# A change to a kernel

A Trainium2 kernel in Tile. Each change is traced through the code before it is run; then its result is given, and at the end why.

## The inputs

From the reference program:

~~~python
D_MODEL = 1024
BATCH = 1
SEQ = 512
DEPTH = 2
N_MIXERS = 2
N_A = (DEPTH + 1) // 2
N_B = DEPTH // 2
MLA_HEADS = 16
MLA_Q_RANK = 512
MLA_KV_RANK = 256
MLA_NOPE = 64
MLA_ROPE = 32
MLA_V = 64
MLA_IN = MLA_Q_RANK + MLA_KV_RANK + MLA_ROPE
DSA_HEADS = 16
DSA_KV_HEADS = 4
DSA_GROUP = DSA_HEADS // DSA_KV_HEADS
DSA_HEAD_DIM = 64
IDX_HEADS = 8
IDX_DIM = 64
TOPK_MAX = 256
DSA_IN = (DSA_HEADS * DSA_HEAD_DIM + 2 * DSA_KV_HEADS * DSA_HEAD_DIM
          + IDX_HEADS * IDX_DIM + IDX_DIM + IDX_HEADS)
MEM_LEN = 256
XA_HEADS = 4
XA_HEAD_DIM = D_MODEL // XA_HEADS
FFN_HIDDEN = -(-8 * D_MODEL // (3 * 256)) * 256
REL_BUCKETS = 32
REL_MAX_DIST = 128
Q_BLOCK = 128
ROPE_BASE = 10000.0
LN_EPS = 1e-5
RMS_EPS = 1e-6
ALPHA = (2 * DEPTH) ** 0.25
BETA = (8 * DEPTH) ** -0.25
kernel_name = "hybrid_mla_dsa_deepnorm_block"
gather_rows = jax.vmap(lambda table, idx: table[idx])
_drawn_inputs = setup_inputs
def setup_inputs(seed: int = 0) -> dict:
    key = jax.random.key(seed)
    ks = jax.random.split(key, 24)
    f32 = jnp.float32
    def w(k, shape, fan_in, scale=1.0):
        return jax.random.normal(k, shape, f32) * (fan_in ** -0.5) * scale
    x = jax.random.normal(ks[0], (BATCH, SEQ, D_MODEL), f32)
    mem = jax.random.normal(ks[1], (BATCH, MEM_LEN, D_MODEL), f32)
    offset = jax.random.randint(ks[2], (BATCH, 1), 0, 1024, dtype=jnp.int32)
    positions = (offset + jnp.arange(SEQ, dtype=jnp.int32)[None, :]).astype(jnp.int32)
    rel_bias = jax.random.normal(ks[3], (REL_BUCKETS, DSA_HEADS), f32) * 0.5
    return {
        "x": x,
        "mem": mem,
        "positions": positions,
        "rel_bias": rel_bias,
        "mla_w_in": w(ks[4], (N_A, D_MODEL, MLA_IN), D_MODEL),
        "mla_q_norm": 1.0 + 0.01 * jax.random.normal(ks[5], (N_A, MLA_Q_RANK), f32),
        "mla_w_uq": w(ks[6], (N_A, MLA_Q_RANK, MLA_HEADS * (MLA_NOPE + MLA_ROPE)), MLA_Q_RANK),
        "mla_kv_norm": 1.0 + 0.01 * jax.random.normal(ks[7], (N_A, MLA_KV_RANK), f32),
        "mla_w_ukv": w(ks[8], (N_A, MLA_KV_RANK, MLA_HEADS * (MLA_NOPE + MLA_V)), MLA_KV_RANK),
        "mla_w_o": w(ks[9], (N_A, MLA_HEADS * MLA_V, D_MODEL), MLA_HEADS * MLA_V, BETA),
        "dsa_w_in": w(ks[10], (N_B, D_MODEL, DSA_IN), D_MODEL),
        "dsa_w_o": w(ks[11], (N_B, DSA_HEADS * DSA_HEAD_DIM, D_MODEL), DSA_HEADS * DSA_HEAD_DIM, BETA),
        "xa_w_q": w(ks[12], (DEPTH, D_MODEL, D_MODEL), D_MODEL),
        "xa_w_kv": w(ks[13], (DEPTH, D_MODEL, 2 * D_MODEL), D_MODEL),
        "xa_w_o": w(ks[14], (DEPTH, D_MODEL, D_MODEL), D_MODEL, BETA),
        "ffn_w_in": w(ks[15], (DEPTH, D_MODEL, 2 * FFN_HIDDEN), D_MODEL),
        "ffn_w_down": w(ks[16], (DEPTH, FFN_HIDDEN, D_MODEL), FFN_HIDDEN, BETA),
        "ln_g": 1.0 + 0.01 * jax.random.normal(ks[17], (DEPTH, 3, D_MODEL), f32),
        "ln_b": 0.01 * jax.random.normal(ks[18], (DEPTH, 3, D_MODEL), f32),
    }
def setup_inputs(seed=0):
    import zlib
    import numpy as np
    out = dict(_drawn_inputs(seed))
    spreads = {}
    factors = {'mla_q_norm': 8.0, 'mla_kv_norm': 8.0}
    for name, (base, spread) in spreads.items():
        noise = np.random.default_rng([zlib.crc32(name.encode()), seed]).standard_normal(out[name].shape)
        drawn = base * np.exp(spread * noise) if base else spread * noise
        out[name] = __import__('jax').numpy.asarray(drawn.astype(out[name].dtype))
    for name, factor in factors.items():
        out[name] = (out[name] * factor).astype(out[name].dtype)
    return out
~~~

## The kernel

This version passes the check below. Parts that the changes do not touch are left out, as marked.

~~~python
import math
from contextlib import ExitStack
import numpy as np
import concourse.bass as bass
import concourse.tile as tile
from concourse import mybir
from concourse.masks import make_identity
from concourse._compat import with_exitstack
F32 = mybir.dt.float32
FR = mybir.dt.float32r
I32 = mybir.dt.int32
AF = mybir.ActivationFunctionType
ALU = mybir.AluOpType
AX = mybir.AxisListType
PSUM = bass.MemoryType.PSUM
DRAM = bass.MemoryType.DRAM
P = 128
S = 512
D = 1024
NT = S // P
NK = D // P
MEM = 256
FFN = 2816
NJ = FFN // P
FFN_GROUPS = ((0, 2), (2, 6), (6, 10), (10, 14), (14, 18), (18, 22))
NG = len(FFN_GROUPS) - 2
F0 = FFN_GROUPS[0][1] * P
FS = FFN_GROUPS[-1][0] * P
ALPHA = 4.0 ** 0.25
LN_EPS = 1e-5
RMS_EPS = 1e-6
BIG = 2.0 ** 100
TOPK = 128
GW = 640
WARM = 8
NV = 256 + 8 + 64
NC0 = 256 + 32 + 16
INV_FREQ = [1.0, 0.5623413324356079, 0.3162277638912201, 0.17782793939113617,
            0.10000000149011612, 0.05623413249850273, 0.03162277489900589, 0.017782794311642647,
            0.009999999776482582, 0.005623413249850273, 0.003162277629598975, 0.0017782794311642647,
            0.0010000000474974513, 0.000562341301701963, 0.0003162277571391314, 0.00017782794020604342]
BUCKET_LO = [0, 1, 2, 3, 4, 5, 6, 7, 8, 9, 10, 11, 12, 13, 14, 15, 16, 19, 21, 24, 27, 31, 35, 40,
             46, 52, 59, 67, 77, 87, 99, 113]
def _constants():
    c = np.zeros((P, 8), np.float32)
    r = np.arange(P)
    c[:, 0] = np.array(INV_FREQ, np.float32)[r % 16]
    sw = (r >= 64) & (r % 32 < 16)
    c[sw, 0] *= -1.0
    c[:64, 1] = 0.25
    c[:64, 2] = np.pi / 2
    lo = np.array(BUCKET_LO, np.float32)
    hi = np.concatenate([lo[1:], [np.float32(3e38)]])
    lo[0] = -3e38
    c[:, 3] = lo[r % 32]
    c[:, 4] = hi[r % 32]
    d = 511.0 - np.arange(GW)
    oh = ((d[None] >= lo[:, None]) & (d[None] < hi[:, None])).astype(np.float32)
    return c, oh
@with_exitstack
def tile_hybrid_mla_dsa_deepnorm_block(ctx: ExitStack, tc: tile.TileContext, A: dict, out: bass.AP):
    nc = tc.nc
    cp = ctx.enter_context(tc.tile_pool(name="cp", bufs=1))
    wp = ctx.enter_context(tc.tile_pool(name="wp", bufs=5))
    tp = ctx.enter_context(tc.tile_pool(name="tp", bufs=2))
    pp = ctx.enter_context(tc.tile_pool(name="pp", bufs=4, space=PSUM))
    dp = ctx.enter_context(tc.tile_pool(name="dp", bufs=1, space=DRAM))
    uid = [0]
    def nm(s):
        uid[0] += 1
        return f"{s}_{uid[0]}"
    def t2(dt=F32, shape=(P, 512)):
        return tp.tile(list(shape), dt, tag="t2", name=nm("t2"), bufs=39)
    def t8(dt=FR, shape=(P, 4, 512)):
        return tp.tile(list(shape), dt, tag="t8", name=nm("t8"), bufs=9)
    def small(n=1):
        return tp.tile([P, n], F32, tag="sm", name=nm("sm"), bufs=32)
    def bank(tag, shape=(P, 512)):
        return pp.tile(list(shape), F32, tag=tag, name=nm("ps"))
    def behind(ins):
        return tc.issue_after(ins.ins) if ins else ExitStack()
    low = [None]
    def split(h, l, src, eng=None, after=None):
        nc.scalar.copy(h, src)
        with behind(after):
            low[0] = (eng or nc.vector).tensor_tensor(l, src, h.bitcast(F32), op=ALU.subtract)
    def split_pe(h, l, ps):
        first = nc.scalar.copy(h, ps)
        nc.tensor.matmul(ps, identn, h, start=False, stop=True, skip_group_check=True)
        nc.scalar.copy(l, ps)
        return first
    def chunk(src, shape, eng=None, after=(None, None)):
        n = int(np.prod(shape[1:]))
        raw = wp.tile([P, 1024], F32, tag="raw", name=nm("raw"), bufs=3)
        with behind(after[0]):
            nc.sync.dma_start(raw[:, :n], src)
        h = wp.tile([P, 1024], FR, tag="wh", name=nm("wh"))
        l = wp.tile([P, 1024], FR, tag="wl", name=nm("wl"))
        split(h[:, :n], l[:, :n], raw[:, :n], eng, after[1])
        if len(shape) == 2:
            return h[:, :n], l[:, :n]
        k = shape[1]
        return (h[:, :n].rearrange("p (k m) -> p k m", k=k), l[:, :n].rearrange("p (k m) -> p k m", k=k))
    def mm3(ps, st, mv, start, stop, more=False):
        nc.tensor.matmul(ps, st[0], mv[0], start=start, stop=False, skip_group_check=more)
        nc.tensor.matmul(ps, st[0], mv[1], start=False, stop=False, skip_group_check=more)
        return nc.tensor.matmul(ps, st[1], mv[0], start=False, stop=stop, skip_group_check=more)
    ident = cp.tile([P, P], F32, name="ident")
    make_identity(nc, ident)
    warm = pp.tile([P, 512], F32, tag="b", name="warm")
    for _ in range(WARM):
        nc.tensor.matmul(warm[:, 0:P], ident, ident, start=True, stop=True)
    identr = cp.tile([P, P], FR, name="identr")
    nc.vector.tensor_copy(identr, ident)
    identn = cp.tile([P, P], FR, name="identn")
    nc.vector.tensor_scalar(identn, ident, -1.0, None, op0=ALU.mult)
    mask = t2()
    nc.gpsimd.memset(mask, 0.0)
    nc.gpsimd.affine_select(out=mask[:, 384:512], in_=mask[:, 384:512], pattern=[[-1, 128]],
                            compare_op=ALU.is_ge, fill=-BIG, base=0, channel_multiplier=1)
    cst = cp.tile([P, 8], F32, name="cst")
    mhalf = cp.tile([P, 1], F32, name="mhalf")
    nc.gpsimd.memset(mhalf, -0.5)
    X = [None, None]
    def x_of(tt):
        return X[tt // 2][:, tt % 2]
    def load_x(src):
        for i in range(2):
            X[i] = t8(F32, (P, 2, D))
            nc.sync.dma_start(X[i], src[2 * P * i:2 * P * i + 2 * P, :].rearrange("(t p) d -> p t d", p=P))
    xsp = dp.tile([S, D], F32, name="xsp")
    scr = dp.tile([5, 16, P, GW], F32, name="scr")
    vscr = dp.tile([16, GW], F32, name="vscr")
    flag = cp.tile([1, 1], I32, name="flag")
    ones = cp.tile([P, 1], F32, name="ones")
    nc.gpsimd.memset(ones, 1.0)
    def hi_lo(src, rows, cols):
        res = []
        for op, arg in ((ALU.arith_shift_right, 16), (ALU.bitwise_and, 0xFFFF)):
            i_ = t2(I32)
            f_ = t2()
            nc.vector.tensor_scalar(i_[:rows, :cols], src, arg, None, op0=op)
            nc.vector.tensor_copy(f_[:rows, :cols], i_[:rows, :cols])
            res.append(f_)
        return res
    raw_x = [t8(F32) for _ in range(2)]
    def threes(tag, dt, bufs=5):
        ts = [wp.tile([P, 1024], dt, tag=tag, name=nm(tag), bufs=bufs) for _ in range(3)]
        return [t[:, 0:3 * NC0].rearrange("p (k m) -> p k m", k=3) for t in ts]
    raw_w = threes("raw", F32, 3)
    xr = A["xT"].rearrange("c p (k t) -> c p k t", k=2)
    wr = A["w_ckv"].rearrange("p (k m) -> p k m", k=NK)
    for i, ks in enumerate((slice(0, 1), slice(1, 3))):
        nc.sync.dma_start(raw_x[0][:, i], xr[0, :, i])
        nc.scalar.dma_start(raw_w[0][:, ks], wr[:, ks])
    nc.sync.dma_start(raw_x[0][:, 2:4], xr[1])
    nc.scalar.dma_start(raw_w[1], wr[:, 3:6])
    nc.sync.dma_start(raw_x[1][:, 0:2], xr[2])
    nc.scalar.dma_start(raw_w[2][:, 0:2], wr[:, 6:8])
    nc.sync.dma_start(raw_x[1][:, 2:4], xr[3])
    posi = t2(I32)
    nc.sync.dma_start(posi, A["positions"].broadcast_to((P, S)))
    nc.sync.dma_start(cst, A["consts"])
    NR, NC = 73, 7
    def general_bias():
        yield
        pn = t2(I32)
        for i in range(2):
            nc.sync.dma_start(pn[:NR, NC * i:NC * i + NC], A["positions"][0, i:i + NR * NC].rearrange("(p c) -> p c", c=NC))
        fh, fl = hi_lo(pn[:NR, :2 * NC], NR, 2 * NC)
        dd = t2()
        for f_, o in ((fh, 0), (fl, NC)):
            nc.vector.tensor_tensor(dd[:NR, o:o + NC], f_[:NR, NC:2 * NC], f_[:NR, 0:NC], op=ALU.subtract)
        nc.vector.scalar_tensor_tensor(dd[:NR, 0:NC], dd[:NR, 0:NC], 65536.0, dd[:NR, NC:2 * NC], op0=ALU.mult, op1=ALU.add)
        nc.vector.tensor_scalar(dd[:NR, 0:NC], dd[:NR, 0:NC], 1.0, None, op0=ALU.not_equal)
# ... lines 176 to 185 left out
        r = nc.values_load(flag[0:1, 0:1], engines=(mybir.EngineType.Pool,), min_val=0, max_val=1)
        with tc.If(r != 0):
            pk_, pq_ = t2(I32), t2(I32)
            g.dma_start(pk_, A["positions"].broadcast_to((P, S)))
# ... lines 190 to 203 left out
            for qt in range(NT):
                c0 = 127 + 384 - 128 * qt
                for kb in range(qt + 1):
# ... lines 207 to 212 left out
                    for b in range(32):
                        now, nxt = ge[b % 2], ge[(b + 1) % 2]
                        if b < 31:
                            g.tensor_scalar(nxt, d, float(BUCKET_LO[b + 1]), None, op0=ALU.is_ge)
                            g.tensor_tensor(now, now, nxt, op=ALU.subtract)
                        for c in range(4):
                            dst = acc[c] if b == 0 else tmp
# ... lines 220 to 230 left out
    def bias_table():
        relb = t2()
        nc.sync.dma_start(relb[0:32, 0:16], A["rel_bias"])
        oh = t2()
        nc.sync.dma_start(oh[0:32], A["onehot"][:, 0:S])
        yield
        pb = bank("a")
        nc.tensor.matmul(pb[0:16], relb[0:32, 0:16], oh[0:32], start=True, stop=True)
        vb, vn = t2(), t2(F32, (P, GW - S))
        nc.scalar.mul(vb[0:16], pb[0:16], 8.0)
        nc.sync.dma_start(vscr[:, 0:S], vb[0:16])
        nc.gpsimd.memset(vn[0:16], -BIG)
        nc.sync.dma_start(vscr[:, S:GW], vn[0:16])
        yield
    def bias_rows(h):
        dst = scr[0, h]
        nc.sync.dma_start(bass.AP(tensor=dst.tensor, offset=dst.offset, ap=[[GW + 1, P], [1, GW - 1]]),
                          vscr[h:h + 1, 0:GW - 1].broadcast_to((P, GW - 1)))
    def rstd_of(var, scale, eps):
        a = small()
        nc.vector.tensor_scalar(a, var, scale, eps, op0=ALU.mult, op1=ALU.add)
        b = small()
        nc.gpsimd.tensor_tensor(b, a, mhalf, op=ALU.pow)
        return b
    def k_of(tiles, k):
        h, l = tiles[k // 4]
        return h[:, k % 4], l[:, k % 4]
    def load_ln(i, j):
        gb = t8(F32, (P, 2, D))
        nc.sync.dma_start(gb[:, 0], A["ln_g"][i, j:j + 1].broadcast_to((P, D)))
        nc.sync.dma_start(gb[:, 1], A["ln_b"][i, j:j + 1].broadcast_to((P, D)))
        return gb
    LASTS = (((0, 512), (512, 1024)), ((0, 768), (768, 1024)))
    TAIL = ((0, 256), (256, 512))
    class Norm:
        def __init__(self, gb, last=False, spill=False):
            self.gb, self.last, self.spill = gb, last, spill
            self.stats = {}
            self.XT = None if last else [(t8(), t8()) for _ in range(2)]
        def stat(self, tt, n, c0=0, c1=512):
            if tt not in self.stats:
                self.stats[tt] = small(24)
                self.ns = {**getattr(self, "ns", {}), tt: 0}
            i = self.ns[tt]
            self.ns[tt] += 1
            nc.vector.bn_stats(self.stats[tt][:, 6 * i:6 * i + 6], x_of(tt)[:, 512 * n + c0:512 * n + c1])
        def finish(self, tt):
            self.affine(tt)
            self.turn(tt)
        def affine(self, tt):
            mv = small(2)
            nc.vector.bn_aggr(mv, self.stats[tt][:, 0:6 * self.ns[tt]].rearrange("p (a b) -> p a b", b=6))
            rs = rstd_of(mv[:, 1:2], 1.0, LN_EPS)
            if self.last:
                for (c0, c1), eng in zip(LASTS[tt == NT - 1], (nc.vector, nc.gpsimd)):
                    sl = slice(c0, c1)
                    nc.vector.scalar_tensor_tensor(x_of(tt)[:, sl], x_of(tt)[:, sl], mv[:, 0:1], self.gb[:, 0, sl],
                                                   op0=ALU.subtract, op1=ALU.mult)
                for (c0, c1), eng in zip(LASTS[tt == NT - 1], (nc.vector, nc.gpsimd)):
                    sl = slice(c0, c1)
                    if eng is nc.vector:
                        eng.scalar_tensor_tensor(x_of(tt)[:, sl], x_of(tt)[:, sl], rs, self.gb[:, 1, sl],
                                                 op0=ALU.mult, op1=ALU.add)
                    else:
                        nc.scalar.mul(x_of(tt)[:, sl], x_of(tt)[:, sl], rs)
                        eng.tensor_tensor(x_of(tt)[:, sl], x_of(tt)[:, sl], self.gb[:, 1, sl], op=ALU.add)
                    nc.sync.dma_start(out[P * tt:P * tt + P, sl], x_of(tt)[:, sl])
                return
            for n in range(2):
                sl = slice(512 * n, 512 * n + 512)
                nc.vector.scalar_tensor_tensor(x_of(tt)[:, sl], x_of(tt)[:, sl], mv[:, 0:1], self.gb[:, 0, sl],
                                               op0=ALU.subtract, op1=ALU.mult)
                nc.vector.scalar_tensor_tensor(x_of(tt)[:, sl], x_of(tt)[:, sl], rs, self.gb[:, 1, sl],
                                               op0=ALU.mult, op1=ALU.add)
        def turn(self, tt, after=None):
            if self.last:
                return
            self.turned = after
            for n in range(2):
                pt = bank("b", (P, 4, P))
                with behind(after):
                    for k in range(4):
                        nc.tensor.transpose(pt[:, k], x_of(tt)[:, 512 * n + P * k:512 * n + P * k + P], ident)
                h, l = self.XT[n]
                split(h[:, :, P * tt:P * tt + P], l[:, :, P * tt:P * tt + P], pt)
            if self.spill:
                nc.sync.dma_start(xsp[P * tt:P * tt + P, :], x_of(tt))
    def residual(ps, tt, n, first, c0=0, c1=512):
        x = x_of(tt)[:, 512 * n + c0:512 * n + c1]
        ps = ps[:, c0:c1]
        if first:
            nc.vector.scalar_tensor_tensor(x, x, ALPHA, ps, op0=ALU.mult, op1=ALU.add)
        else:
            nc.vector.tensor_tensor(x, x, ps, op=ALU.add)
    def out_proj(src, w, kc, norm, first, pins=()):
        nk = 2 * kc
        def weights(n, c):
            pin = pins[kc * n + c] if pins else (None, None)
            return chunk(w(n, c), (P, 2, 512), nc.gpsimd if pin[1] else None, pin)
        for n in range(2):
            ws = [weights(n, c) for c in range(kc)] if n else None
            if n == 0:
                ps = [bank("b") for _ in range(NT)]
                for c in range(kc):
                    wh, wl = weights(n, c)
                    for i in range(2):
                        k = 2 * c + i
                        sh, sl = src(k)
                        for tt in range(NT):
                            ts_ = slice(P * tt, P * tt + P)
                            mm3(ps[tt], (sh[:, ts_], sl[:, ts_]), (wh[:, i], wl[:, i]), k == 0, k == nk - 1)
                for tt in range(NT):
                    residual(ps[tt], tt, n, first)
                    if norm:
                        norm.stat(tt, n)
            else:
                for tt in range(NT):
                    ts_ = slice(P * tt, P * tt + P)
                    parts = TAIL if norm.last and tt == NT - 1 else ((0, 512),)
                    for c0, c1 in parts:
                        p1 = bank("b")
                        for k in range(nk):
                            sh, sl = src(k)
                            wh, wl = ws[k // 2]
                            mm3(p1[:, c0:c1], (sh[:, ts_], sl[:, ts_]), (wh[:, k % 2, c0:c1], wl[:, k % 2, c0:c1]), k == 0, k == nk - 1)
                        early = len(parts) > 1
                        if tt and c0 == 0 and not early:
                            norm.finish(tt - 1)
                        residual(p1, tt, n, first, c0, c1)
                        norm.stat(tt, n, c0, c1)
                        if c0 == 0 and early:
                            norm.finish(tt - 1)
                norm.finish(NT - 1)
    def out_proj_tm(src, w, kc, norm):
        ws = [[chunk(w(n, c), (P, 2, 512)) for c in range(kc)] for n in range(2)]
        for tt in range(NT):
            ts_ = slice(P * tt, P * tt + P)
            def part(ps, n, k, c0, c1):
                sh, sl = src(k)
                wh, wl = ws[n][k // 2]
                return mm3(ps[:, c0:c1], (sh[:, ts_], sl[:, ts_]), (wh[:, k % 2, c0:c1], wl[:, k % 2, c0:c1]),
                           k == 0, k == 2 * kc - 1)
            first = [bank("b") for _ in range(2)] if tt == 0 else None
            if first:
                for k in range(2 * kc):
                    for n in range(2):
                        part(first[n], n, k, 0, 512)
            for n in range(2):
                parts = TAIL if n and norm.last and tt == NT - 1 else ((0, 512),)
                for c0, c1 in parts:
                    ps = first[n] if first else bank("b")
                    for k in range(0 if first else 2 * kc):
                        end = part(ps, n, k, c0, c1)
                        if tt > 1 and n == 0 and k == 1:
                            norm.turn(tt - 2, end)
                    if tt and n == 0:
                        norm.affine(tt - 1)
                    residual(ps, tt, n, False, c0, c1)
                    norm.stat(tt, n, c0, c1)
        norm.affine(NT - 1)
    HALVES = ((0, 256), (256, 512))
    def proj(ps, w, XT, cols):
        for k in range(NK):
            xh, xl = k_of(XT, k)
            end = mm3(ps[:, cols[0]:cols[1]], (w[0][:, k], w[1][:, k]),
                      (xh[:, cols[0]:cols[1]], xl[:, cols[0]:cols[1]]), k == 0, k == NK - 1)
        return end
    def proj_tiles(ws, XT, halves, norm=None):
        pss = [bank("a") for _ in ws]
        if halves:
            for cols in HALVES:
                for i, (ps, w) in enumerate(zip(pss, ws)):
                    end = proj(ps, w, XT, cols)
                    if norm and cols[0] == 0 and i in (0, 2):
                        norm.turn(2 + i // 2, end)
        else:
            for ps, w in zip(pss, ws):
                proj(ps, w, XT, (0, 512))
        return pss
    class Softmax:
        def __init__(self, parts):
            self.parts = parts
            self.nb, self.sm = small(4), small(4)
        def exp(self, i, src, scale, in1=None, after=None):
            Sx, nb = self.parts[i], self.nb[:, i:i + 1]
            if in1 is not None:
                nc.vector.tensor_tensor_reduce(out=Sx, in0=src, in1=in1, op0=ALU.add, op1=ALU.min,
                                               scale=-scale, scalar=3e38, accum_out=nb)
                src, scale = Sx, -1.0
            else:
                nc.vector.tensor_reduce(nb, src, axis=AX.X, op=ALU.max)
                nc.vector.tensor_scalar(nb, nb, -scale, None, op0=ALU.mult)
            with behind(after):
                nc.scalar.activation(Sx, src, AF.Exp, bias=nb, scale=scale, accum_out=self.sm[:, i:i + 1])
        def bcast(self, dst):
            rc = small(4)
            nc.vector.reciprocal(rc, self.sm)
            self.spread = nc.gpsimd.tensor_copy(dst, rc.unsqueeze(2).broadcast_to((P, 4, 64)))
            return self.parts
        def normalise(self):
            rc = small(4)
            nc.vector.reciprocal(rc, self.sm)
            for i, Sx in enumerate(self.parts):
                nc.vector.tensor_scalar(Sx, Sx, rc[:, i:i + 1], None, op0=ALU.mult)
            return self.parts
    def ts_of(tt):
        return slice(P * tt, P * tt + P)
    XT = [(t8(), t8()) for _ in range(2)]
# ... lines 439 to 441 left out
    def trig():
# ... lines 443 to 454 left out
        MAGIC = 1.5 * 2.0 ** 23
        for sh in (20, 10, 0):
            s = 2.0 ** sh
            if sh:
                with behind(low[0] if sh < 20 else None):
                    nc.vector.tensor_scalar(kk, ang, 1.0 / (two_pi * s), MAGIC, op0=ALU.mult, op1=ALU.add)
            else:
                nc.vector.tensor_scalar(kk, ang, 1.0 / two_pi, cst[:, 1:2], op0=ALU.mult, op1=ALU.add)
                nc.vector.tensor_scalar(kk, kk, MAGIC, None, op0=ALU.add)
            nc.vector.tensor_scalar(kk, kk, MAGIC, None, op0=ALU.subtract)
            for q in pieces:
                nc.vector.scalar_tensor_tensor(ang, kk, -q * s, ang, op0=ALU.mult, op1=ALU.add)
# ... lines 467 to 481 left out
    for c in range(4):
# ... lines 483 to 491 left out
        for i in range(2):
            k = 2 * c + i
            xh, xl = k_of(XT, k)
            for tt in range(NT):
                ts_ = ts_of(tt)
                mm3(ps2[tt][:, 0:NC0], (xh[:, ts_], xl[:, ts_]), (whs[k // 3][:, k % 3], wls[k // 3][:, k % 3]),
                    k == 0, k == NK - 1)
    steps = trig()
    next(steps)
    krs = []
    for tt in range(NT):
# ... lines 503 to 507 left out
    gq, gkv = t2(), t2()
    nc.sync.dma_start(gq, A["q_norm"].broadcast_to((P, 512)))
    nc.sync.dma_start(gkv[:, 0:256], A["kv_norm"].broadcast_to((P, 256)))
    pk = t2()
    wcq = [chunk(A["w_cq"][c], (P, 2, 512)) for c in range(4)]
    next(steps)
    def rope_key():
        pkb = bank("a")
        for tt in range(NT):
            nc.tensor.transpose(pkb[:, ts_of(tt)], krs[tt].rearrange("p a b c -> p (a b c)"), ident)
        nc.scalar.copy(pk, pkb)
    def rms_t(ps, n, tt, g, dst):
        jk = t2()
        ss = small()
        nc.scalar.activation(jk[:, :n], ps[:, :n], AF.Square, accum_out=ss)
        rs = rstd_of(ss, 1.0 / n, RMS_EPS)
        cn = t2()
        nc.vector.scalar_tensor_tensor(cn[:, :n], ps[:, :n], rs, g, op0=ALU.mult, op1=ALU.mult)
        pt = bank("b", (P, 4, P))
        for k in range(n // P):
            nc.tensor.transpose(pt[:, k], cn[:, P * k:P * k + P], ident)
        ts_ = slice(P * tt, P * tt + P)
        split(dst[0][:, :, ts_], dst[1][:, :, ts_], pt[:, 0:n // P])
    MSC = 96.0 ** -0.5
    wts = {}
    V = {}
    OF = {}
# ... lines 535 to 549 left out
    for tt in range(NT):
# ... lines 551 to 559 left out
        if tt:
            rms_t(ps2[tt], 256, tt, gkv[:, 0:256], ckv)
            rms_t(psq[tt - 1], 512, tt - 1, gq, cq)
            if tt < 3:
                next(steps)
        if tt == 2:
            ka = t2()
# ... lines 567 to 574 left out
    for i, k8 in enumerate(K8):
        if i == 0:
            nc.scalar.copy(k8[0:64, 2], ka[0:64])
            nc.scalar.copy(k8[64:128, 0], ka[0:64])
            nc.vector.tensor_tensor(k8[0:64, 3], ka[0:64], k8[0:64, 2].bitcast(F32), op=ALU.subtract)
            nc.vector.tensor_tensor(k8[64:128, 1], ka[0:64], k8[0:64, 2].bitcast(F32), op=ALU.subtract)
        else:
            nc.gpsimd.tensor_copy(k8[0:64, 2:4], K8[0][0:64, 2:4].bitcast(F32))
# ... lines 583 to 607 left out
    def mla_scores(h, q):
# ... lines 609 to 612 left out
        for qt in range(NT):
            n = P * (qt + 1)
            N = max(n, 256)
# ... lines 616 to 620 left out
    def mla_t(h, sx):
# ... lines 622 to 624 left out
        of, rb = OF[pr]
        Ss = sx.bcast(rb[:, :, e])
        PT = []
# ... lines 628 to 640 left out
    def mla_pv(h, PT):
        pr, e = h // 2, h % 2
        of, rb = OF[pr]
        po = bank("a")
        for kb in range(NT):
            Ph, Pl = PT[kb]
            m0 = min(P * kb, 256)
            vst = V[h // 4][:, kb, h % 4]
            nc.tensor.matmul(po[:, m0:], vst, Ph[:, m0:], start=(kb == 0), stop=False)
            nc.tensor.matmul(po[:, m0:], vst, Pl[:, m0:], start=False, stop=(kb == NT - 1))
        tmp = t2()
        nc.scalar.copy(tmp[0:64], po[64:128])
# ... lines 653 to 664 left out
    table = bias_table()
    next(table)
    OT8 = (t8(), t8())
    qs = {0: mla_proj(0), 1: mla_proj(1)}
    Ss = {0: mla_scores(0, qs[0])}
    qs[2] = mla_proj(2)
    for h in range(16):
        PT = mla_t(h, Ss.pop(h))
# ... lines 673 to 679 left out
        if h == 0:
            next(table)
        else:
            bias_rows(h - 1)
    bias_rows(15)
    load_x(A["x"])
    def load_mem():
        m = []
        for c in range(2):
            raw = wp.tile([P, 4, 256], F32, tag="raw", name=nm("raw"), bufs=3)
            nc.sync.dma_start(raw, A["memT"][c])
            for i in range(2):
                h, l = t2(FR, (P, 2, 256)), t2(FR, (P, 2, 256))
                split(h, l, raw[:, 2 * i:2 * i + 2])
                m += [(h[:, 0], l[:, 0]), (h[:, 1], l[:, 1])]
        return m
# ... lines 696 to 718 left out
    def cross(i, XT, m, kv0):
        OT = []
        kvs = {0: kv0}
        pairs = []
        steps = iter(())
        def more(n):
            for _ in range(n):
                next(steps, None)
        def q_proj(hd):
            ws = [chunk(A["xa_q"][i, 2 * hd + dt], (P, NK, P)) for dt in range(2)]
            pq = proj_tiles(ws, XT, hd == 0)
            Q = []
            for dt in range(2):
                q = (t2(FR), t2(FR))
                split(q[0], q[1], pq[dt])
                Q.append(q)
            return Q
        def scores(hd, Q):
            Kt = kvs[hd][0]
            Sp = [t2(), t2()]
            sx = Softmax([Sp[qt // 2][:, 256 * (qt % 2):256 * (qt % 2) + 256] for qt in range(NT)])
            for qt in range(NT):
                ps = bank("b" if hd < 2 else "a")
                ts_ = slice(P * qt, P * qt + P)
                for dt in range(2):
                    mm3(ps[:, 0:256], (Q[dt][0][:, ts_], Q[dt][1][:, ts_]), (Kt[0][:, dt], Kt[1][:, dt]), dt == 0, dt == 1)
                sx.exp(qt, ps[:, 0:256], 1.0 / 16.0)
            return sx
        def turned(sx):
            Ss = sx.normalise()
            PT = []
            for mb in range(2):
                pt = bank("a")
                for qt in range(NT):
                    nc.tensor.transpose(pt[:, P * qt:P * qt + P], Ss[qt][:, P * mb:P * mb + P], ident)
                p_ = (t2(FR), t2(FR))
                split(p_[0], p_[1], pt)
                PT.append(p_)
            return PT
# ... lines 758 to 774 left out
                pairs.append(sp_operands(*eo))
        Q = q_proj(0)
        for hd in range(4):
            if hd == 1:
                W = sp_weights(A["xa_og"][i])
            Ss = scores(hd, Q)
            if hd < 3:
                more(1)
                Q = q_proj(hd + 1)
                more(2)
            else:
                more(3)
            PT = turned(Ss)
            if hd < 3:
                more(1)
                kvs[hd + 1] = xa_kv(i, hd + 1, m)
                more(1)
            else:
                more(3)
            pv(hd, PT)
            if hd == 1:
                steps = sp_steps(pairs, W, set())
                more(1)
            elif hd == 2:
                more(1)
        for _ in steps:
            pass
        return OT
    def sp_operands(e, o):
        lo, hi = slice(0, 256), slice(256, 512)
        s12, s34 = t2(), t2()
        g = nc.gpsimd
        a11, oh, ol = t2(FR), t2(FR), t2(FR)
        split(a11[:, lo], a11[:, hi], e[:, lo])
        split(oh, ol, o)
        g.tensor_tensor(s12[:, lo], e[:, hi], o[:, hi], op=ALU.add)
        g.tensor_tensor(s12[:, hi], s12[:, lo], e[:, lo], op=ALU.subtract)
        g.tensor_tensor(s34[:, lo], e[:, lo], e[:, hi], op=ALU.subtract)
        g.tensor_tensor(s34[:, hi], o[:, lo], s12[:, hi], op=ALU.subtract)
        s12h, s12l, s34h, s34l = t2(FR), t2(FR), t2(FR), t2(FR)
        split(s12h, s12l, s12)
        split(s34h, s34l, s34)
        return {"A11": (a11[:, lo], a11[:, hi]), "A12": (oh[:, lo], ol[:, lo]), "A22": (oh[:, hi], ol[:, hi]),
                "S1": (s12h[:, lo], s12l[:, lo]), "S2": (s12h[:, hi], s12l[:, hi]),
                "S3": (s34h[:, lo], s34l[:, lo]), "S4": (s34h[:, hi], s34l[:, hi])}
    def sp_weights(src, after=None):
        if src.shape[1] == 4:
            r1, r3 = t8(F32), t8(F32)
            nc.sync.dma_start(r1, src)
            B11, B12, B22, B21, T2, T3 = [r1[:, i] for i in range(4)] + [r3[:, i] for i in range(2)]
        else:
            r1, r2, r3 = t8(F32), t8(F32), t8(F32)
            nc.sync.dma_start(r1, src[:, 0:4])
            nc.sync.dma_start(r2, src[:, 4:8])
            B11, B12, B22, B21, T2, T3 = [r[:, 2 * i:2 * i + 2].rearrange("p a b -> p (a b)")
                                          for r in (r1, r2, r3) for i in range(2)]
        g = nc.gpsimd
        with behind(after):
            g.tensor_tensor(T3, B22, B12, op=ALU.subtract)
        g.tensor_tensor(B12, B12, B11, op=ALU.subtract)
        g.tensor_tensor(T2, B22, B12, op=ALU.subtract)
        return {"B11": B11, "T1": B12, "B22": B22, "B21": B21, "T2": T2, "T3": T3}
    def sp_steps(pairs, W, touched):
        c1, c2 = [bank("b"), bank("b")], [bank("b"), bank("b")]
        def radd(ps, tt, n):
            x = x_of(tt)[:, 512 * n:512 * n + 512]
            if (tt, n) in touched:
                nc.vector.tensor_tensor(x, x, ps, op=ALU.add)
            else:
                nc.vector.scalar_tensor_tensor(x, x, ALPHA, ps, op0=ALU.mult, op1=ALU.add)
                touched.add((tt, n))
        prods = (("A11", "B11", c1, True, (0, 0)), ("A12", "B21", c2, True, (0, 0)),
                 ("S2", "T2", c1, False, (0, 1)), ("S1", "T1", c2, True, (2, 1)),
                 ("S4", "B22", c2, False, (0, 1)), ("S3", "T3", c1, False, (2, 1)),
                 ("A22", "T4", c1, False, (2, 0)))
        for op, wn, ps, start, (t0, n) in prods:
            h = wp.tile([P, 1024], FR, tag="wh", name=nm("wh"))
            l = wp.tile([P, 1024], FR, tag="wl", name=nm("wl"))
            m = 512 * len(pairs)
            split(h[:, :m], l[:, :m], W[wn])
            if wn == "B21":
                nc.gpsimd.tensor_tensor(W["B21"], W["B21"], W["T2"], op=ALU.subtract)
                W["T4"] = W["B21"]
            yield
            for t in range(2):
                ts_ = slice(P * t, P * t + P)
                for i, pr in enumerate(pairs):
                    cs = slice(512 * i, 512 * i + 512)
                    mm3(ps[t], (pr[op][0][:, ts_], pr[op][1][:, ts_]), (h[:, cs], l[:, cs]),
                        start and i == 0, i == len(pairs) - 1, not start)
                radd(ps[t], t0 + t, n)
            yield
    def ffn(i, prev, norm_of, between=None):
        XT = prev.XT
        touched = set()
        steps = iter(())
        def gate(pg, pu):
            sg = t2()
            nc.scalar.activation(sg, pg, AF.Silu)
            nc.vector.tensor_tensor(sg, pu, sg, op=ALU.mult)
            if last:
                hh = (t2(FR), t2(FR))
                split(hh[0], hh[1], sg)
                H.append(hh)
            return sg
        H = []
        for gi, (j0, j1) in enumerate(FFN_GROUPS):
            last = gi == len(FFN_GROUPS) - 1
            if between:
                next(between, None)
            pairs = []
            if gi and not last:
                W = sp_weights(A["ffn_dg"][i, gi - 1])
            for j in range(j0, j1, 2):
                if j == 0:
                    ws = [chunk(A["ffn_in"][i, jj, gu], (P, NK, P), nc.gpsimd if jj + gu == 1 else None)
                          for jj in (j, j + 1) for gu in range(2)]
                    pss = proj_tiles(ws, XT, True, prev)
                    W = sp_weights(A["ffn_d0"][i], prev.turned)
                    eo = [gate(pss[2 * jj], pss[2 * jj + 1]) for jj in range(2)]
                else:
                    eo = []
                    for jj in (j, j + 1):
                        pgu = []
                        for gu in range(2):
                            w = chunk(A["ffn_in"][i, jj, gu], (P, NK, P))
                            next(steps, None)
                            ps = bank("a")
                            proj(ps, w, XT, (0, 512))
                            next(steps, None)
                            pgu.append(ps)
                        eo.append(gate(*pgu))
                if not last:
                    pairs.append(sp_operands(*eo))
            if not last:
                steps = sp_steps(pairs, W, touched)
        norm = norm_of()
        out_proj_tm(lambda k: H[k], lambda n, c: A["ffn_dl"][i, n, c], len(H) // 2, norm)
        return norm
    norm = Norm(load_ln(0, 0))
    out_proj(lambda k: OTs[k], lambda n, c: A["mla_o"][n, c], 4, norm, True)
    mem = load_mem()
    kv0 = xa_kv(0, 0, mem)
    OT = cross(0, norm.XT, mem, kv0)
    norm = Norm(load_ln(0, 1))
    out_proj_tm(lambda k: OT[k], lambda n, c: A["xa_o"][0, n, c], 2, norm)
    norm = ffn(0, norm, lambda: Norm(load_ln(0, 2), spill=True), general_bias())
    r = nc.values_load(flag[0:1, 0:1], engines=(mybir.EngineType.SP,), min_val=0, max_val=1)
    XT = norm.XT
    def stack_q(ps, QA, QB):
        nc.scalar.copy(QA[0:64], ps[0:64])
        nc.scalar.copy(QB[64:128], ps[64:128])
        nc.vector.tensor_tensor(QA[64:128], ps[0:64], QA[0:64].bitcast(F32), op=ALU.subtract)
        nc.vector.tensor_tensor(QB[0:64], ps[64:128], QB[64:128].bitcast(F32), op=ALU.subtract)
    def stack_q_pool(ps, QA, QB):
        f = t2()
        nc.scalar.copy(f, ps)
        nc.scalar.copy(QA[0:64], ps[0:64])
        nc.scalar.copy(QB[64:128], ps[64:128])
        nc.gpsimd.tensor_tensor(QA[64:128], f[0:64], QA[0:64].bitcast(F32), op=ALU.subtract)
        nc.gpsimd.tensor_tensor(QB[0:64], f[64:128], QB[64:128].bitcast(F32), op=ALU.subtract)
    wvs = [chunk(A["w_vi"][:, NV * k0:NV * k1], (P, k1 - k0, NV), nc.gpsimd if k0 == 3 else None)
           for k0, k1 in ((0, 3), (3, 6), (6, 8))]
    VD = t8(FR, (P, 4, 4, P))
    pk = bank("b")
    wi = cp.tile([P, NT, 8], F32, name="wi")
    for tt in range(NT):
        pv = bank("a")
        ts_ = slice(P * tt, P * tt + P)
        for k in range(NK):
            xh, xl = k_of(XT, k)
            w = wvs[k // 3]
            end = mm3(pv[:, 0:NV], (xh[:, ts_], xl[:, ts_]), (w[0][:, k % 3], w[1][:, k % 3]), k == 0, k == NK - 1)
            if (tt, k) in ((0, NK - 1), (2, NK // 2 - 1)):
                norm.turn(2 + tt // 2, end)
        pv4 = pv[:, 0:256].rearrange("p (g d) -> p g d", g=4)
        split(VD[:, tt, :, 0:64], VD[:, tt, :, 64:128], pv4)
        nc.vector.tensor_scalar(wi[:, tt], pv[:, 256:264], 8.0 ** -0.5, None, op0=ALU.mult)
        ki = t2(F32, (P, 2, 64))
        nc.scalar.copy(ki, pv[:, 264:NV].unsqueeze(1).broadcast_to((P, 2, 64)))
        nc.tensor.transpose(pk[:, ts_], ki.rearrange("p a b -> p (a b)"), ident)
    KIA, KIB = t2(FR), t2(FR)
    split(KIA, KIB, pk)
    masks = [None] + [t2() for _ in range(1, NT)]
    for j in range(4):
# ... lines 960 to 963 left out
        for qt in range(1, NT):
# ... lines 965 to 967 left out
            for e in range(2):
                h = 2 * j + e
                ps = bank("b")
                nc.tensor.matmul(ps[:, :n], qi[e][:, ts_], KIA[:, :n], start=True, stop=False)
                nc.tensor.matmul(ps[:, :n], qi[e][:, ts_], KIB[:, :n], start=False, stop=True)
                rl = t2()
                nc.scalar.activation(rl[:, :n], ps[:, :n], AF.Relu, scale=0.125)
# ... lines 975 to 982 left out
    MK = t8()
    def topk(qt, its):
        n = P * (qt + 1)
        acc = masks[qt]
        for it in its:
            m8 = tp.tile([P, 8], F32, tag="m8", name=nm("m8"), bufs=4)
            nc.vector.max(out=m8, in_=acc[:, :n])
            nc.vector.match_replace(out=acc[:, :n], in_to_replace=m8, in_values=acc[:, :n], imm_value=-3e38)
        if its[-1] < TOPK // 8 - 1:
            return
        mk = MK[:, qt]
        nc.vector.tensor_scalar(mk[:, :n], acc[:, :n], -2e38, -BIG, op0=ALU.is_gt, op1=ALU.mult)
        masks[qt] = mk
    todo = [(qt, [i]) for qt in range(1, NT) for i in range(TOPK // 8)]
    NTK, NTI = 5, 1
    KA, KB = [], []
    for j in range(2):
        for _ in range(2):
            topk(*todo.pop(0))
        (pk,) = proj_tiles([chunk(A["w_k"][j], (P, NK, P), nc.gpsimd)], XT, False)
        kt_ = t8()
        for e in range(2):
# ... lines 1005 to 1008 left out
            ref = ka[64 * e:64 * e + 64].bitcast(F32)
            nc.vector.tensor_tensor(kb[64 * e:64 * e + 64], src, ref, op=ALU.subtract)
            nc.scalar.copy(kb[64 - 64 * e:128 - 64 * e], kb[64 * e:64 * e + 64].bitcast(F32))
            KA.append(ka)
            KB.append(kb)
    def dsa_bias(qt, g):
# ... lines 1015 to 1021 left out
        for i, bt in enumerate(bts):
            read = nc.sync.dma_start(bt[:, :, 0:n],
                                     scr[bass.ds(r * (1 + qt), 1), 4 * g + m * i:4 * g + m * i + m, :,
                                         c0:c0 + n].rearrange("a h p k -> p (a h) k"))
# ... lines 1026 to 1030 left out
    def dsa_scores(qt, g):
        n = P * (qt + 1)
        N = max(n, 256)
# ... lines 1034 to 1036 left out
        for i in range(4):
            ps = bank("b")
            if qt:
                nc.tensor.matmul(ps[:, :N], identr, masks[qt][:, :N], start=True, stop=False)
            nc.tensor.matmul(ps[:, :N], Q[4 * g + i][:, ts_], KA[g][:, :N], start=qt == 0, stop=False)
            nc.tensor.matmul(ps[:, :N], Q[4 * g + i][:, ts_], KB[g][:, :N], start=False, stop=True)
            sx.exp(i, ps[:, :n], 0.125, bt[i], copies[-1] if copies else None)
        return sx
    def dsa_t(qt, g, sx):
# ... lines 1046 to 1048 left out
        PT = []
# ... lines 1050 to 1061 left out
    def dsa_pv(qt, g, rb, PT):
# ... lines 1063 to 1071 left out
        for kb in range(qt + 1):
            nc.tensor.matmul(po, VD[:, kb, g], PT[kb][0], start=(kb == 0), stop=False)
            nc.tensor.matmul(po, VD[:, kb, g], PT[kb][1], start=False, stop=(kb == qt))
        tmp = t2()
        nc.scalar.copy(tmp[0:64], po[64:128])
        OF = t2(F32, (P, 2, P))
# ... lines 1078 to 1085 left out
        for i in range(2):
            oh_, ol_ = OTd[2 * g + i]
            if qt < 3:
                nc.gpsimd.tensor_copy(oh_[:, ts_], OF[:, i])
                nc.gpsimd.tensor_tensor(ol_[:, ts_], OF[:, i], oh_[:, ts_].bitcast(F32), op=ALU.subtract)
            else:
                split(oh_[:, ts_], ol_[:, ts_], OF[:, i])
    items = [(qt, g) for qt in range(NT) for g in range(4)]
    LA = 12
    Ss, PT = {}, {}
    def run_s(i):
        if i < 16:
            Ss[i] = dsa_scores(*items[i])
    def run_t(i):
        PT[i] = dsa_t(*items[i], Ss.pop(i))
    steps = {3: "s0", 4: "t0 s1", 5: "p0 t1", 6: "s2 p1", 7: "t2"}
    def run(word):
        kind, i = word[0], int(word[1:])
        if kind == "p":
            dsa_pv(*items[i], *PT.pop(i))
        else:
            (run_s if kind == "s" else run_t)(i)
    for j in range(8):
        if j < 5:
            first_bias.append(dsa_bias(j // 4, j % 4))
        for _ in range(min(NTK, len(todo))):
            topk(*todo.pop(0))
        (pq,) = proj_tiles([chunk(A["w_q"][j], (P, NK, P), nc.gpsimd)], XT, False)
        if j < 2:
            qa, qb = q8[:, 2 * j], q8[:, 2 * j + 1]
# ... lines 1116 to 1118 left out
        Q += [qa, qb]
        for word in steps.get(j, "").split():
            run(word)
    run_s(4)
# ... lines 1123 to 1142 left out
    OT = cross(1, norm.XT, mem, kv0)
    norm = Norm(load_ln(1, 1))
    out_proj_tm(lambda k: OT[k], lambda n, c: A["xa_o"][1, n, c], 2, norm)
    ffn(1, norm, lambda: Norm(load_ln(1, 2), last=True))
def _fm(w):
    k, m = w.shape
    return w.reshape(k // P, P, m // P, P).transpose(2, 1, 0, 3).reshape(m // P, P, k)
def _tm(w, kk, n):
    k, m = w.shape
    return w.reshape(k // (P * kk), kk, P, m // n, n).transpose(3, 0, 2, 1, 4).reshape(m // n, k // (P * kk), P, kk * n)
def _quarters(w, pairs):
    w = w.reshape(-1, pairs, 2, P, 2, 512)
    q = [w[:, :, a, :, b].transpose(0, 2, 1, 3) for a, b in ((0, 0), (0, 1), (1, 1), (1, 0))]
    return np.concatenate(q, 2)
def layout(inputs):
    I = {k: np.asarray(v) for k, v in inputs.items()}
# ... lines 1159 to 1194 left out
    f["ffn_in"] = np.stack([np.stack([_fm(I["ffn_w_in"][i][:, :FFN]), _fm(I["ffn_w_in"][i][:, FFN:])], 1) for i in range(2)])
    f["ffn_dg"] = np.stack([_quarters(I["ffn_w_down"][i][F0:FS], 2) for i in range(2)])
    f["ffn_d0"] = np.stack([_quarters(I["ffn_w_down"][i][:F0], 1)[0] for i in range(2)])
    f["ffn_dl"] = np.stack([_tm(I["ffn_w_down"][i][FS:], 2, 512) for i in range(2)])
    f["ln_g"] = I["ln_g"]
# ... lines 1200 to 1202 left out
def kernel(**inputs):
    import concourse.bacc as _bacc
    from concourse.bass_utils import run_bass_kernel_spmd as _run
    f = layout(inputs)
    nc = _bacc.Bacc("TRN2", target_bir_lowering=False, num_devices=1)
    arrays = {f"in_{k}_dram": v for k, v in f.items()}
    A = {k: nc.dram_tensor(f"in_{k}_dram", v.shape, mybir.dt.from_np(v.dtype), kind="ExternalInput").ap()
         for k, v in f.items()}
    out = nc.dram_tensor("out_0_dram", (S, D), F32, kind="ExternalOutput").ap()
    with tile.TileContext(nc) as tc:
        tile_hybrid_mla_dsa_deepnorm_block(tc, A, out)
    r = _run(nc, [arrays], core_ids=[0])
    return r.results[0]["out_0_dram"].reshape(1, S, D)
~~~

## The check

Each version is built for the chip and then run in the instruction-level simulator with its race detector on. The run must end, and the outputs must be finite and agree with the reference within bounds. A version can fail by a data race, a semaphore race, a deadlock, NaN or inf, wrong values, a read of memory that it has not written, or a refusal by the build. The simulator fills memory that was never written with NaN and refuses most reads of bytes that still belong to an earlier tile. Tile gives a tile its slot at its first write; tiles of one tag take their slots in the order in which the code first writes them, while other ready work may be reordered; a deadlock over slots is found when the kernel is built. The race detector takes semaphore waits and drains, with what follows from them, as order. Queue order serves between TensorE's matmuls and transposes, except in the row-tile case below; on another engine it does not order a compute instruction's write after an earlier compute instruction's read, whatever the distance. It also counts as data races, when nothing orders them, two engines on one PSUM bank and 32-partition quadrant, reads included; two matmuls from different row tiles of one tiling mode into one bank and quadrant; and two Pool instructions in which different Q7 cores both read or both write the same 16 partitions, the cores being counted from each operand's start partition. A wait on an engine's compute instruction covers its earlier compute instructions. Most reads of SBUF or PSUM bytes last written under another tensor's name are refused, padding included.

## Change 1, to the kernel above

~~~diff
--- before.py
+++ after.py
@@ -79,7 +79,7 @@
         return pp.tile(list(shape), F32, tag=tag, name=nm("ps"))
     def behind(ins):
         return tc.issue_after(ins.ins) if ins else ExitStack()
-    low = [None]
+    low, load = [None], [None]
     def split(h, l, src, eng=None, after=None):
         nc.scalar.copy(h, src)
         with behind(after):
@@ -93,7 +93,7 @@
         n = int(np.prod(shape[1:]))
         raw = wp.tile([P, 1024], F32, tag="raw", name=nm("raw"), bufs=3)
         with behind(after[0]):
-            nc.sync.dma_start(raw[:, :n], src)
+            load[0] = nc.sync.dma_start(raw[:, :n], src)
         h = wp.tile([P, 1024], FR, tag="wh", name=nm("wh"))
         l = wp.tile([P, 1024], FR, tag="wl", name=nm("wl"))
         split(h[:, :n], l[:, :n], raw[:, :n], eng, after[1])
@@ -305,7 +305,6 @@
         def turn(self, tt, after=None):
             if self.last:
                 return
-            self.turned = after
             for n in range(2):
                 pt = bank("b", (P, 4, P))
                 with behind(after):
@@ -820,7 +819,8 @@
     def sp_weights(src, after=None):
         if src.shape[1] == 4:
             r1, r3 = t8(F32), t8(F32)
-            nc.sync.dma_start(r1, src)
+            with behind(after):
+                nc.sync.dma_start(r1, src)
             B11, B12, B22, B21, T2, T3 = [r1[:, i] for i in range(4)] + [r3[:, i] for i in range(2)]
         else:
             r1, r2, r3 = t8(F32), t8(F32), t8(F32)
@@ -829,8 +829,7 @@
             B11, B12, B22, B21, T2, T3 = [r[:, 2 * i:2 * i + 2].rearrange("p a b -> p (a b)")
                                           for r in (r1, r2, r3) for i in range(2)]
         g = nc.gpsimd
-        with behind(after):
-            g.tensor_tensor(T3, B22, B12, op=ALU.subtract)
+        g.tensor_tensor(T3, B22, B12, op=ALU.subtract)
         g.tensor_tensor(B12, B12, B11, op=ALU.subtract)
         g.tensor_tensor(T2, B22, B12, op=ALU.subtract)
         return {"B11": B11, "T1": B12, "B22": B22, "B21": B21, "T2": T2, "T3": T3}
@@ -883,14 +882,16 @@
             if between:
                 next(between, None)
             pairs = []
-            if gi and not last:
-                W = sp_weights(A["ffn_dg"][i, gi - 1])
+            first = gi == 1
+            if gi == 0:
+                W = {}
+            elif not last and not first:
+                WN = sp_weights(A["ffn_dg"][i, gi - 1])
             for j in range(j0, j1, 2):
                 if j == 0:
                     ws = [chunk(A["ffn_in"][i, jj, gu], (P, NK, P), nc.gpsimd if jj + gu == 1 else None)
                           for jj in (j, j + 1) for gu in range(2)]
                     pss = proj_tiles(ws, XT, True, prev)
-                    W = sp_weights(A["ffn_d0"][i], prev.turned)
                     eo = [gate(pss[2 * jj], pss[2 * jj + 1]) for jj in range(2)]
                 else:
                     eo = []
@@ -898,15 +899,23 @@
                         pgu = []
                         for gu in range(2):
                             w = chunk(A["ffn_in"][i, jj, gu], (P, NK, P))
-                            next(steps, None)
+                            if first and gu:
+                                W.update(sp_weights(A["ffn_d0"][i], load[0]))
+                                WN = sp_weights(A["ffn_dg"][i, 0])
+                                first = False
+                            if not first:
+                                next(steps, None)
                             ps = bank("a")
                             proj(ps, w, XT, (0, 512))
-                            next(steps, None)
+                            if not first:
+                                next(steps, None)
                             pgu.append(ps)
                         eo.append(gate(*pgu))
                 if not last:
                     pairs.append(sp_operands(*eo))
             if not last:
+                if gi:
+                    W = WN
                 steps = sp_steps(pairs, W, touched)
         norm = norm_of()
         out_proj_tm(lambda k: H[k], lambda n, c: A["ffn_dl"][i, n, c], len(H) // 2, norm)
~~~

### Trace

**Step 1. The hunks, in order.**
- `low, load = [None], [None]` adds a one-entry list beside `low`.
- `chunk` stores the raw load's SP instruction in `load[0]`. Tag `raw` (3 slots) and its shape are unchanged.
- `turn` no longer stores `self.turned`.
- `sp_weights`, four-part branch: the DMA into `r1` (tag `t8`, 9 slots) goes inside `behind(after)`.
- `sp_weights`: the Pool subtraction into `T3` loses its `behind(after)`.
- `ffn`, top of a group: group 0 gets an empty `W`, group 1 loads nothing, and groups 2 to 4 load into `WN`.
- `ffn`, j == 0: the load of `ffn_d0` is removed.
- `ffn`, inner loop: in group 1 at the first `gu == 1`, both `ffn_d0` and `ffn_dg[i, 0]` are loaded. Both `next(steps, None)` calls are guarded by `not first`.
- `ffn`, end of group: `W = WN` when `gi` is nonzero.

**Step 2. Does the generator of group 0 see its weights?** Group 0 has j = 0 only. It makes `pairs` with one entry, skips `W = WN` because `gi` is 0, and runs `steps = sp_steps(pairs, W, touched)` with `W` the empty dict. A generator body does not run at the call, so `W["B11"]` is not looked up there. In group 1 `W` is not rebound before `W.update(sp_weights(...))`, which mutates the same dict object. `first` is then cleared, and the first `next` runs straight after, looking up `W[wn]` with `wn = "B11"`. All six keys are present. `T4` is written into that dict during the B21 product, and the last product reads it. No KeyError arises.

**Step 3. Are all seven products issued before group 1 replaces `steps`?** `sp_steps` has 7 products with 2 yields each, so 14 resumptions reach the last yield. Group 1 covers jj = 2, 3, 4, 5 with gu = 0, 1, which is 8 visits. The visit (2, 0) has `first` true and skips both calls. At (2, 1) `first` becomes False before the first call. So 7 visits × 2 calls = 14.
- Call 1: banks c1 and c2, and the split of B11.
- Call 2: the matmuls of A11·B11 and `radd`, then the yield.
- Call 7: the split of `T1`, the fourth product.
- Call 14: the matmuls of A22·T4 and its `radd`, then the final yield.

Only the end of the loop is left behind that yield. The count fits with nothing to spare, and no product is dropped.

**Step 4. Groups 2 to 5.** Group 2 has `first` False, so `WN = sp_weights(A["ffn_dg"][i, 1])`, while the running generator keeps its own dict as a parameter. It makes 16 calls, more than 14. Groups 3 and 4 load indices 2 and 3. Group 1 loaded index 0, so the indices 0 to 3 pair with groups 1 to 4 as before. Group 5 is last, loads nothing, makes 16 calls and finishes group 4's products. Its gates fill `H`. `WN` is bound at every end of group that reads it.

**Step 5. Are shape and operand right for d0?** `_quarters(..., 1)[0]` gives a middle dimension of 4, so the `src.shape[1] == 4` branch is taken and `r1` holds four 512-column quarters. With one pair, m = 512 and `split(h[:, :512], ...)` reads a [128, 512] piece. T3 is `r3[:, 1]` and T2 is `r3[:, 0]`. Both are written in full by Pool before the ScalarE and VectorE splits read them, and the upper half of `r3` is never read. All Pool operands are in SBUF, which GpSimd needs since it has no PSUM access, as the Trainium skill's PSUM page says.

**Step 6. Can the new edge close a cycle?** `load[0]` at this point is the raw load of (jj 2, gu 1), just traced by `chunk`. The DMA into `r1` is also on SP, so the edge places it behind that load. The load needs a `raw` slot, freed by the splits of an earlier chunk. Those need `wh` and `wl` slots, freed by projections that use XT and banks of tag `a`. None of these needs `r1` or a step of the generator. No `next(between, None)` lies between load and edge, so the `tc.If` in `general_bias` does not split them. The edge points only backwards.

**Step 7. Slots of tag `t8`.** Live in ffn: XT takes 4 and X takes 2, together 6. The printed d0 tiles make 8, and dg's `r1` makes 9. dg's `r2` waits until d0's `r1` or `r3` is released, after the last readers of step 3. Does a reader need `dg`? Group 0's products read d0 quarters, the operand tiles, `wh`/`wl` slots and four banks of tag `b`, never dg. The chunk loads of jj 3 to 5 also sit on SP, but they are other ready work that may go before the waiting `r2`. First writes run d0 r1, d0 r3, dg r1, dg r2, dg r3, and the two d0 tiles hold slots before anything of dg. The consumer of dg begins only in group 2. There the old three tiles plus the new three again exceed the slots, and `r1` of dg[1] waits on readers that do not need it. The chain has no return edge.

**Step 8. `wh`, `wl` and PSUM.** The order is now chunk(2,0), chunk(2,1), the split of B11, chunk(3,0) and so on. Each piece is consumed by the following projection or `next`, so few of the 5 slots are open at once. Banks c1 and c2 take all four of tag `b`, first written at call 2. The transposes of `prev.turn` used `b` in group 0 and their splits were traced there. Projections of group 1 use tag `a`. Group 2's generator takes four `b` tiles after all accesses of group 0's banks are traced, and the paused generator adds none.

**Step 9. Data order.** `radd` on x_of rows of tiles 0 to 3 comes after the transposes that read them, and Tile orders these from the tile accesses. `touched` starts empty, so the ALPHA scaling is applied once per (tt, n), as before. The removed `behind` added no wait. T3 still waits for the DMA into `r1`, whose bytes B22 and B12 it reads. The in-place `B12 - B11` comes after T3's read in trace order, and Tile carries this write-after-read.

**Step 10. The dropped attribute.** `prev.turned` was read only in the removed line among printed code. The method `turn` and the local function `turned(sx)` are separate names. Lines of `cross`, `xa_kv` and others are left out and are not guessed at.

**Step 11. The hidden `general_bias`.** The part of its body that runs at the top of group 1 now precedes d0's first write in trace order, where it followed it before. Its printed tiles are of tag `t2`, and it is partly left out. Nothing printed takes a `t8` slot or touches `W`.

**Step 12. Weighing.** No fault was found. The riskiest new access is the late read of `W["B11"]`, together with the exact fit of 14 resumptions. The line `W.update(sp_weights(A["ffn_d0"][i], load[0]))`, placed before the first guarded `next`, closes the read, and the count in step 3 closes the fit. The remaining risk is a slot deadlock at the build from the moved `t8` loads, which step 7 argues against. The forecast is that the version passes.

Verdict before the run: it passes the check (chance of passing: 88 in 100).

### Result

The version passed the check. It also gave the right result on a Trainium2 chip.

## Why change 1 passed

A near version deadlocked:

~~~text
DeadlockException: Deadlock detected!
Tile t8_1063_4749 (needed by I-4751, InstDMACopy from kernel.py::823) is waiting for a slot of tag 't8' of pool 'tp' (bufs=9); all of that tag's slots are held by t8_1053_4704, t8_1054_4705, t8_1055_4706, t8_658_2508, t8_659_2510, t8_971_4191, t8_972_4192, t8_973_4193, t8_974_4194.
Tile raw_1101_4953 (needed by I-4954, InstDMACopy from kernel.py::96) is waiting for a slot of tag 'raw' of pool 'wp' (bufs=3); all of that tag's slots are held by raw_1073_4799, raw_1079_4843, raw_1095_4910.
If the tiles on a line above must be live at the same time, raise bufs= for their tag or give some of them another tag.
[cut]
~~~

From that version to this one:

~~~diff
--- before.py
+++ after.py
@@ -886,5 +886,5 @@
             if gi == 0:
                 W = {}
-            elif not last:
+            elif not last and not first:
                 WN = sp_weights(A["ffn_dg"][i, gi - 1])
             for j in range(j0, j1, 2):
@@ -902,4 +902,5 @@
                             if first and gu:
                                 W.update(sp_weights(A["ffn_d0"][i], load[0]))
+                                WN = sp_weights(A["ffn_dg"][i, 0])
                                 first = False
                             if not first:
~~~

The place most likely to break is the order in which `t8` tiles are first written. In `ffn`, XT holds 4 of the 9 slots and X holds 2, so 3 are free.

The near version ran `WN = sp_weights(A["ffn_dg"][i, gi - 1])` at the top of group 1. Its `r1`, `r2` and `r3` took those 3 slots, in the message likely `t8_1053_4704` to `t8_1055_4706`. The `r1` of `ffn_d0` then found none: it is `t8_1063_4749`, since line 823, which the message names, is the DMA into `r1` in the four-part branch, and only `ffn_d0` takes that branch here. The dg tiles' last readers are the steps of group 1's generator, which are traced in group 2, after group 0's generator. Their `wh`/`wl` tiles come after those of the d0 splits, and the d0 splits need that `r1`. The waiting `raw` tile is likely a follow-on.

Here `elif not last and not first:` skips that early load, and `WN = sp_weights(A["ffn_dg"][i, 0])` follows the d0 load. The 2 d0 tiles make 8 and dg's `r1` makes 9. dg's `r2` waits only for d0 tiles, whose readers need nothing from dg.

The deciding rule, that tiles of one tag are first written in code order, comes from the check's text. The slot counts come from the code, and the message confirms them.

The trace in hindsight. The forecast was right, and step 7 decided it. Its count of 4 + 2 + 2 + 1 = 9 and its question whether any d0 reader needs dg are the real risk, and the near version shows the reverse order locking up.

Step 3's 7 × 2 = 14 calls recounts correctly, as do the 16 calls of step 4.

Step 8 has one false detail: "Banks c1 and c2 take all four of tag `b`, first written at call 2". Call 2 writes only the two c1 banks. c2 is first written at call 4, with `A12`. Nothing rests on it. Step 7's "The consumer of dg begins only in group 2" is also too broad: the Pool subtractions in `sp_weights` read the dg tiles in group 1. Only the products begin in group 2, and they hold the last reads, so the slot argument stands.

Step 10 and step 11 touch left-out lines and say so. The pass settles the slot doubt of step 12 and the hidden-line doubts for this build.

To carry over. When a change moves loads that share a tag, list the tiles in first-write order with the slots already held. Then check that, for each tile that finds all slots held, at least one holder is released by work that needs neither that tile nor one of its tag written after it.
